# A change to a kernel

A Trainium2 kernel in raw Bass. Each change is traced through the code before it is run; then its result is given, and at the end why.

## The inputs

From the reference program:

~~~python
D_MODEL = 1024
BATCH = 1
SEQ = 128
DEPTH = 2
DEC_BATCH = 1
DEC_SEQ = 256
PAST_LEN = 128
GRID_W = 64
Q_BLOCK = 128
RET_CHUNK = 128
ROPE_BASE = 10000.0
EPS = 1e-6
MLA_HEADS = 8
MLA_NOPE = 64
MLA_ROPE = 32
MLA_V = 64
MLA_Q_LORA = 384
MLA_KV_LORA = 256
GQA_HEADS = 8
GQA_KV_HEADS = 2
GQA_HD = 64
RET_HEADS = 4
RET_DK = 64
RET_DV = 128
DIFF_HEADS = 4
DIFF_D = 64
DIFF_DV = 128
N_BRANCH = 4
BRANCH_W = 512
N_EXPERTS = 32
TOP_K = 4
N_GROUPS = 4
TOPK_GROUPS = 2
EXPERT_FF = 256
SHARED_FF = 256
ROUTE_SCALE = 2.5
IN_COLS = (MLA_Q_LORA + MLA_KV_LORA + MLA_ROPE
           + (GQA_HEADS + 2 * GQA_KV_HEADS) * GQA_HD
           + RET_HEADS * (2 * RET_DK + 2 * RET_DV)
           + DIFF_HEADS * (4 * DIFF_D + DIFF_DV)
           + N_BRANCH * D_MODEL)
kernel_name = "hybrid_diffusion_prefix_trunk_step"
~~~

The reference program's inputs, by name, type and shape:

~~~text
x_prompt: float32 [1, 128, 1024]
x_sample: float32 [1, 256, 1024]
cache_mla_ckv: float32 [1, 2, 128, 256]
cache_mla_kpe: float32 [1, 2, 128, 32]
cache_gqa_k: float32 [1, 2, 128, 2, 64]
cache_gqa_v: float32 [1, 2, 128, 2, 64]
cache_diff_k: float32 [1, 2, 128, 4, 2, 64]
cache_diff_v: float32 [1, 2, 128, 4, 128]
state_ret: float32 [1, 2, 2, 4, 64, 128]
c: float32 [1, 1024]
c_ctx: float32 [1024]
w_mod: float32 [2, 1024, 6144]
b_mod: float32 [2, 6144]
g_pre1: float32 [2, 1024]
g_post1: float32 [2, 1024]
g_pre2: float32 [2, 1024]
g_post2: float32 [2, 1024]
w_in: float32 [2, 1024, 8608]
g_mla_q: float32 [2, 384]
w_mla_uq: float32 [2, 384, 768]
g_mla_kv: float32 [2, 256]
w_mla_ukv: float32 [2, 256, 1024]
g_gqa_q: float32 [2, 64]
g_gqa_k: float32 [2, 64]
ret_decay: float32 [2, 2, 4]
g_ret: float32 [2, 512]
diff_lambda: float32 [2, 4, 64]
g_diff: float32 [2, 128]
w_br: float32 [2, 4, 512, 1024]
w_out: float32 [2, 1024, 1024]
w_router: float32 [2, 1024, 32]
b_router: float32 [2, 32]
w_exp_gu: float32 [2, 32, 1024, 512]
w_exp_down: float32 [2, 32, 256, 1024]
w_sh_gu: float32 [2, 1024, 512]
w_sh_down: float32 [2, 256, 1024]
~~~

## The kernel

This version passes the check below. Parts that the changes do not touch are left out, as marked.

~~~python
import math
from contextlib import ExitStack
import numpy as np
import concourse.bass as bass
from concourse import mybir
P = 128
D = 1024
KD = D // P
T = 3
DEPTH = 2
F32 = mybir.dt.float32
U32 = mybir.dt.uint32
ALU = mybir.AluOpType
ACT = mybir.ActivationFunctionType
AX = mybir.AxisListType.X
EPS = 1e-6
C = 512
Q_LORA, KV_LORA, M_ROPE, M_NOPE, M_V, M_HEADS = 384, 256, 32, 64, 64, 8
M_HD = M_NOPE + M_ROPE
HALF = M_HEADS // 2
HD, G_HEADS, G_KV = 64, 8, 2
R_HEADS, R_DK, R_DV = 4, 64, 128
F_HEADS, F_DV = 4, 128
# ... lines 24 to 28 left out
SEG = {}
_at = 0
for _name, _n in (("cq", Q_LORA), ("ckv", KV_LORA + M_ROPE), ("gq", G_HEADS * HD), ("gkv", 2 * G_KV * HD),
                  ("rqk", 2 * R_HEADS * R_DK), ("rv", R_HEADS * R_DV), ("rg", R_HEADS * R_DV),
                  ("dq", F_HEADS * 2 * HD), ("dk", F_HEADS * 2 * HD), ("dv", F_HEADS * F_DV)):
    SEG[_name] = (_at, _n)
    _at += _n
ZC = _at
SEGS = list(SEG)
Z_CQ, Z_CKV, Z_KPE = 0, Q_LORA, Q_LORA + KV_LORA
Z_GQ, Z_GK = SEG["gq"][0], SEG["gkv"][0]
Z_GV = Z_GK + G_KV * HD
Z_RQ = SEG["rqk"][0]
Z_RK = Z_RQ + R_HEADS * R_DK
# ... lines 43 to 50 stand in the diff
    GAIN[_name] = slice(_at, _at + _n)
    _at += _n
GAINS = _at
K_ID, K_DF, K_DB, K_MF, K_MB, K_C64 = 0, 128, 256, 384, 512, 640
K_S64, K_C32, K_S32, K_POS, K_IOTA, K_N = 768, 896, 960, 1024, 1028, 1060
RANK_COLS = NE * NE
def constants():
# ... lines 58 to 65 left out
    for d, at_c, at_s in ((64, K_C64, K_S64), (32, K_C32, K_S32)):
# ... lines 67 to 70 left out
        for a, pos in enumerate((n // 64, n % 64)):
# ... lines 72 to 78 left out
    k[:, K_POS:K_POS + 4] = np.stack([p + 1, P - p, P - 1 - p, p], 1)
# ... lines 80 to 86 left out
class PsumJobs:
    def __init__(self):
        self.number, self.taker, self.rank, self.banks, self.before = {}, {}, {}, {}, {}
        self.taken = {"act": 0, "dve": 0}
        self.last = {}
    def add(self, key, taker, bank=None):
        assert key not in self.number
# ... lines 94 to 96 left out
        self.rank[key] = self.taken[taker]
        self.banks[key] = self.number[key] % 8 if bank is None else bank
        self.before[key] = self.last.get(self.banks[key])
# ... lines 100 to 102 left out
    def bank(self, key):
        return self.banks[key]
# ... lines 105 to 211 left out
STEP = (("xt0", "act"), ("xt1", "dve"), ("gu", "dve"), ("aT", "act"), ("y0", "act"), ("y1", "dve"))
TURN_JOBS, TURN_TAKEN = 2 * len(STEP), 6
JOBS = plan_jobs()
# ... lines 215 to 230 left out
def trunk(nc, a):
    J = JOBS
    with ExitStack() as ctx:
        def sb(name, n, parts=P):
            return ctx.enter_context(nc.sbuf_tensor(name, [parts, n], F32))
        const = sb("const", K_N)
        x = sb("x", T * D)
        hT = sb("hT", KD * T * P)
        zf = sb("zf", 13824)
        W = sb("W", SLOTS * SLOT)
        silT = sb("silT", KD * 2)
        gains = sb("gains", GAINS)
# ... lines 243 to 247 left out
        lamv = sb("lamv", 8)
        rdec = sb("rdec", 8)
        small = sb("small", 64)
        mu = sb("mu", 12)
        rrec = sb("rrec", 8)
        stat = sb("stat", 36)
        rs = sb("rs", 36)
        dec = sb("dec", 32)
# ... lines 256 to 259 left out
        kT = sb("kT", 2 * 4 * 4 * P)
# ... lines 261 to 269 left out
        c_dv = sb("c_dv", F_HEADS * F_DV)
        state0 = sb("state0", R_HEADS * R_DV)
        kdup = sb("kdup", 4 * G_KV * 2 * HD)
        rtmp = sb("rtmp", (G_HEADS + G_KV) * HD)
        psum = ctx.enter_context(nc.psum_tensor("psum", [P, 8, C], F32))
        names = ["psum_filled", "act_emptied", "dve_emptied", "params_in", "bmod_in",
                 "x_squared", "var_ready", "head_rs", "earlier_in", "root_ready", "xn_ready", "modT_ready",
                 "gp_ready", "dve_link", "act_link", "pool_link", "cq_ready", "ckv_ready",
                 "gqa_ready", "kdup_ready", "diff_roped", "qm_roped", "km_ready", "max_ready",
# ... lines 279 to 285 stand in the diff
        sems = [nc.alloc_semaphore(n) for n in names + landed_names]
        S = dict(zip(names + landed_names, sems))
        const_in = nc.alloc_semaphore("const_in")
        silc_in = nc.alloc_semaphore("silc_in")
# ... lines 290 to 293 left out
        def cview(at, n):
            return const[:, at:at + n]
# ... lines 296 to 308 left out
        kTv = kT[:, :].rearrange("p (s b n) -> p s b n", s=2, b=4)
        rsv = rs[:, :].rearrange("p (t n) -> p t n", t=T)
        statv = stat[:, :].rearrange("p (t n) -> p t n", t=T)
        kdv = kdup[:, :].rearrange("p (t k c d) -> p t k c d", t=4, k=G_KV, c=2)
        cqT = kT[:, 2048:2048 + 3 * T * P].rearrange("p (k n) -> p k n", k=3)
        ckvT = qT[:, 1536:1536 + 2 * 4 * P].rearrange("p (k n) -> p k n", k=2)
        qfb = vm[:, 0:T * R_HEADS * 2 * R_DK].rearrange("p (t h f d) -> p t h f d", t=T, h=R_HEADS, f=2)
        kfb = km[:, :].rearrange("p (t h f d) -> p t h f d", t=T, h=R_HEADS, f=2)
        qfbT = kTv[:, 0].rearrange("p b n -> p (b n)")[:, 0:4 * T * P].rearrange("p (h n) -> p h n", h=4)
        state1 = kTv[:, 0].rearrange("p b n -> p (b n)")[:, 1536:2048].rearrange("p (h v) -> p h v", h=R_HEADS)
        state2 = vm[:, 1536:2048].rearrange("p (h v) -> p h v", h=R_HEADS)
        state0v = state0[:, :].rearrange("p (h v) -> p h v", h=R_HEADS)
        state_ctx = c_dk
        mask = kdup[:, 0:512].rearrange("p (h n) -> p h n", h=R_HEADS)
        AT = [r.rearrange("p (h n) -> p h n", h=R_HEADS) for r in (PTb[:, 0:512], Pb[:, 0:512], Pb[:, 512:1024])]
        maskb = kdup[:, 512:1024].rearrange("p (h n) -> p h n", h=R_HEADS)
# ... lines 325 to 329 left out
        merged = z[:, :, Z_MERGED:Z_MERGED + D]
# ... lines 331 to 352 left out
        before = earlier.rearrange("p (i j) -> p i j", i=NE)
# ... lines 354 to 370 left out
        def bank(key, n=C, parts=slice(0, P)):
            return psum[parts, J.bank(key), 0:n]
# ... lines 373 to 380 left out
        def in_turn(turn, e, name):
            order = [(i, n) for i in range(2) for n, _ in STEP]
            at = order.index((e, name))
            taker = dict(STEP)[name]
            rank = sum(dict(STEP)[n] == taker for _, n in order[:at + 1])
# ... lines 386 to 389 left out
        def job_emptied(turn, e, name, less=0):
            _, sem, n = in_turn(turn, e, name)
# ... lines 392 to 400 left out
            def link(ins):
                n[0] += 1
                ins.then_inc(sem, 1)
                eng.wait_ge(sem, n[0])
# ... lines 405 to 437 left out
        def out_cols(g, h, t):
            if g in ("ma", "mb"):
                h = h + (HALF if g == "mb" else 0)
                return z[:, t, Z_CQ + M_V * h:Z_CQ + M_V * (h + 1)]
            if g == "g":
                return z[:, t, Z_GQ + HD * h:Z_GQ + HD * (h + 1)]
            return z[:, t, Z_DQ + F_DV * h:Z_DQ + F_DV * (h + 1)]
        with nc.Block() as block:
            @block.sync
            def _(sp):
                sp.dma_start(const[:, :], a["consts"]).then_inc(const_in, 16)
# ... lines 449 to 454 left out
            def _(act):
# ... lines 456 to 459 left out
                act.dma_start(a["y_slots"].rearrange("(p i) n -> p i n", i=NT)[:, NE:, :],
                              vm[:, None, 0:D].to_broadcast([P, NT - NE, D])).then_inc(zeros_out, 16)
            @block.vector
            def _(dve):
                nc.vector.memset(vm[:, 0:D], 0.0).then_inc(zeros_ready, 1)
        with nc.Fori(0, DEPTH) as l:
            with nc.Block() as block:
                @block.sync
                def _(sp):
                    def source(key):
# ... lines 470 to 472 left out
                        if kind == "z":
                            at, n = SEG[key[1]]
                            return rows(a["w_in"], l)[:, at:at + n], KD, n
                        if kind == "gl":
                            at = ZC + key[1] * D + key[2] * C
# ... lines 478 to 535 left out
                def _(pool):
# ... lines 537 to 543 left out
                    for n, at in enumerate((2 * D, 5 * D)):
                        pool.dma_start(a["gate_rows"][n], modrow[:, at:at + D]).then_inc(S["gates_out"], 16)
# ... lines 546 to 549 left out
                    pool.dma_start(row("diff_k"), z[:, 0, Z_DK:Z_DK + 512]).then_inc(S["cache_out"], 16)
# ... lines 551 to 554 left out
                    link(nc.gpsimd.tensor_tensor(qk, qk, rsv[:, :, 2:2 + heads, None].to_broadcast([P, T, heads, HD]), ALU.mult))
                    for g, h0, h1 in (("gq", 0, G_HEADS), ("gk", G_HEADS, heads)):
                        gain = gains[:, None, None, GAIN[g]].to_broadcast([P, T, h1 - h0, HD])
# ... lines 558 to 561 left out
                    for t in (1, 2):
                        link(rope(nc.gpsimd, link, t, qk[:, t], rtmp[:, :], heads, HD, K_C64, K_S64))
# ... lines 564 to 570 left out
                    for t in (1, 2):
                        for at in (Z_DQ, Z_DK):
                            ins = rope(nc.gpsimd, link, t, z[:, t, at:at + 512].rearrange("p (h d) -> p h d", d=HD), rtmp[:, :],
                                       2 * F_HEADS, HD, K_C64, K_S64)
                            if (t, at) != (2, Z_DK):
                                link(ins)
                    ins.then_inc(S["diff_roped"], 1)
                    pool.wait_ge(*emptied(("KV", 0)))
                    for r in range(2):
# ... lines 580 to 585 stand in the diff
                        pool.dma_start(gpost, spread(rows(a["g_post1" if n == 0 else "g_post2"], l))).then_inc(S["gates_in"], 16)
                    pool.wait_ge(*filled(("R", T - 1)))
                    nc.gpsimd.memset(ones, 1.0).then_inc(S["ones_ready"], 1)
                    pool.wait_ge(*filled(("mgT", 0)))
# ... lines 590 to 629 left out
                def _(act):
# ... lines 631 to 634 left out
                    for n, name in enumerate(("g_pre1", "g_pre2")):
                        dma(gpre[:, n * KD:(n + 1) * KD], rows(a[name], l).rearrange("(k p) -> p k", p=P), scattered=True)
                    for g, name in (("q", "g_mla_q"), ("kv", "g_mla_kv"), ("gq", "g_gqa_q"), ("gk", "g_gqa_k"),
                                    ("ret", "g_ret"), ("diff", "g_diff")):
                        dma(gains[:, GAIN[g]], spread(rows(a[name], l)))
                    dma(lamp[:, :], spread(rows(a["diff_lambda"], l).rearrange("a b -> (a b)")))
                    dma(lamv[:, 6:8], rows(a["lam_init"], l))
# ... lines 642 to 653 left out
                    def square_rows(v, junk_rows, sem):
                        for t in range(T):
                            nc.scalar.activation(junk_rows[:, t], v[:, t], ACT.Square,
                                                 accum_out=stat[:, t:t + 1]).then_inc(S[sem], 1)
                    def root(n, site):
                        act.wait_ge(S["var_ready"], site + 1)
                        nc.scalar.activation(rs[:, 0:n], stat[:, 0:n], ACT.Sqrt).then_inc(S["root_ready"], 1)
                    square_rows(xv, junk, "x_squared")
                    root(T, 0)
                    def modulated(name, n):
                        for k in range(KD):
                            act.wait_ge(*filled((name, k)))
                            for v, cols in ((0, slice(0, P)), (1, slice(P, T * P))):
                                ins = nc.scalar.activation(hTv[:, k, cols], psum[:, J.bank((name, k)), cols], ACT.Identity,
                                                           scale=modTv[:, 2 * n + 1, k, v:v + 1], bias=modTv[:, 2 * n, k, v:v + 1])
# ... lines 669 to 674 stand in the diff
                        for t in range(T):
# ... lines 676 to 697 stand in the diff
                            if i < len(m):
                                key = m[i]
                                n = P * len(keys_of(key[2]))
# ... lines 701 to 703 left out
                                if i >= 4:
                                    act.wait_ge(*emptied(("O",) + m[i - 4]))
                                nc.scalar.activation(Pb[:, (i % 3) * 384:(i % 3) * 384 + n], bank(("S",) + key, n), ACT.Exp,
                                                     bias=nmax[:, i % 4:i % 4 + 1], scale=1.0,
                                                     accum_out=rsum[:, i % 4:i % 4 + 1]).then_inc(S["act_emptied"], 1)
                            if 2 <= i < len(m) + 2 and J.taker[("PT",) + m[i - 2]] == "act":
                                empty_turned(i - 2, m)
                    def empty_turned(i, m):
# ... lines 712 to 714 left out
                        if i >= 2:
                            act.wait_ge(*filled(("O",) + m[i - 2]))
                        nc.scalar.activation(PTb[:, (i % 2) * 384:(i % 2) * 384 + n], bank(key, n),
                                             ACT.Copy).then_inc(S["act_emptied"], 1)
                    for c, g in enumerate(("ma", "mb")):
                        for t in range(T):
# ... lines 721 to 723 left out
                            nc.scalar.activation(qmv[:, t], bank(("qm", c, t), 384).rearrange("p (h d) -> p h d", h=HALF),
                                                 ACT.Copy).then_inc(S["act_emptied"], 1)
                        for h in range(HALF):
# ... lines 727 to 729 left out
                            nc.scalar.activation(qTv[0:M_HD, c, h, :], bank(("mqT", c, h), 384, slice(0, M_HD)), ACT.Copy,
                                                 scale=M_HD ** -0.5).then_inc(S["act_emptied"], 1)
                        softmax_maps(g)
                    for b in range(4):
                        act.wait_ge(*filled(("gqT", b)))
                        nc.scalar.activation(qTv[:, 0, b, :], bank(("gqT", b), 384), ACT.Copy,
                                             scale=HD ** -0.5).then_inc(S["act_emptied"], 1)
                    softmax_maps("g")
                    act.wait_ge(*filled(("gkT", 1)))
                    for h in range(R_HEADS):
                        nc.scalar.activation(mask[:, h], cview(K_DF, P), ACT.Exp, scale=small[:, 32 + h:33 + h])
                        ins = nc.scalar.activation(maskb[:, h], cview(K_DB, P), ACT.Exp, scale=small[:, 36 + h:37 + h])
                    ins.then_inc(S["masks_raw"], 1)
                    for b in range(4):
                        act.wait_ge(*filled(("dqT", b)))
                        nc.scalar.activation(qTv[:, 1, b, :], bank(("dqT", b), 384), ACT.Copy,
                                             scale=HD ** -0.5).then_inc(S["act_emptied"], 1)
                    m = MAPS["d"]
                    for i in range(len(m) + 2):
                        if i < len(m):
                            n = P * len(keys_of(m[i][2]))
                            for w in range(2):
# ... lines 752 to 758 left out
                                nc.scalar.activation(Pb[:, s * 384:s * 384 + n], bank((("S1", "S2")[w],) + m[i], n), ACT.Exp,
                                                     bias=nmax[:, r:r + 1], scale=1.0,
                                                     accum_out=rsum[:, r:r + 1]).then_inc(S["act_emptied"], 1)
                        if 1 <= i < len(m) + 1:
                            empty_turned(i - 1, m)
# ... lines 764 to 770 stand in the diff
                    for b in range(2):
                        act.wait_ge(*filled(("rkT", b)))
                        nc.scalar.activation(qTv[:, 0, 2 + b, :], bank(("rkT", b), 384), ACT.Copy).then_inc(S["act_emptied"], 1)
                    for h in range(R_HEADS):
                        act.wait_ge(*filled(("qfbT", h)))
# ... lines 776 to 782 stand in the diff
                        for c in range(2):
                            for t in range(T):
                                i = (n * 2 + c) * T + t
# ... lines 786 to 793 stand in the diff
                        nc.scalar.activation(hTv[:, k, :], bank(("mgT", k), 384), ACT.Copy).then_inc(S["act_emptied"], 1)
                    for c in range(2):
                        for t in range(T):
                            act.wait_ge(*filled(("out", c, t)))
                            nc.scalar.activation(m_row[:, t, c * C:(c + 1) * C], bank(("out", c, t)), ACT.Copy).then_inc(S["act_emptied"], 1)
                    act.wait_ge(*emptied(("out", 1, T - 1)))
                    square_rows(m_row, merged, "x_squared")
                    root(T, 3)
                    act.wait_ge(S["x_ready"], 1)
                    square_rows(xv, cmpj, "x_squared")
                    root(T, 4)
                    modulated("h2", 1)
                    for t in range(T):
                        act.wait_ge(*filled(("hrow", t, 1)))
                        nc.scalar.activation(xn2[:, t, C:], bank(("hrow", t, 1)), ACT.Copy).then_inc(S["act_emptied"], 1)
                    act.wait_ge(*filled(("route",)))
                    nc.scalar.activation(rt[:, R_EXP], bank(("route",), T * NE).rearrange("p (t e) -> p t e", t=T), ACT.Exp,
                                         scale=-1.0).then_inc(S["act_emptied"], 1)
# ... lines 812 to 816 left out
                    for t in range(T + 1):
# ... lines 818 to 820 left out
                        if t:
                            act.wait_ge(*filled(("aT", "s", t - 1)))
                            nc.scalar.activation(aT[:, (t - 1) % 2].rearrange("p f n -> p (f n)"), bank(("aT", "s", t - 1), FF),
                                                 ACT.Copy).then_inc(S["act_emptied"], 1)
                    for i in range(2):
                        act.wait_ge(*filled(("xt", i, 0)))
                        nc.scalar.activation(xT[:, i, 0:4].rearrange("p k n -> p (k n)"), psum[:, BANK_XT, :], ACT.Copy).then_inc(S["act_emptied"], 1)
                    act.wait_ge(*filled(("gu", 0)))
                    nc.scalar.activation(silu[:, 0, :], psum[:, BANK_GU, 0:FF], ACT.Silu).then_inc(S["silu_ready"], 1)
                    turns = turns_of(act)
                    def steps(turn, last=False):
                        for e in range(2):
                            less = LESS["filled"][e] if last else 0
                            if not last:
                                act.wait_ge(*job_filled(turn, e, "xt0"))
                                nc.scalar.activation(xT[:, e, 0:4].rearrange("p k n -> p (k n)"), psum[:, BANK_XT, :],
                                                     ACT.Copy).then_inc(S["act_emptied"], 1)
                            if not (last and e == 1):
                                act.wait_ge(*job_filled(turn, e, "gu", 2 if last else 0))
                                nc.scalar.activation(silu[:, 1 - e, :], psum[:, BANK_GU + 1 - e, 0:FF], ACT.Silu).then_inc(S["silu_ready"], 1)
                            act.wait_ge(*job_filled(turn, e, "aT", less))
                            nc.scalar.activation(aT[:, e].rearrange("p f n -> p (f n)"), psum[:, BANK_AT, 0:FF],
                                                 ACT.Copy).then_inc(S["act_emptied"], 1)
                            act.wait_ge(*job_filled(turn, e, "y0", less))
                            act.wait_ge(S[f"y_written{e}"], turn * 16 + 16)
                            nc.scalar.activation(yrow[:, e, 0:C], psum[:, BANK_Y, :], ACT.Copy).then_inc(S["act_emptied"], 1)
# ... lines 847 to 853 left out
                def _(dve):
                    V = nc.vector
                    link = linker(dve, S["dve_link"])
                    def variance(at, n, count, site):
                        V.tensor_scalar(stat[:, at:at + n], stat[:, at:at + n], 1.0 / count, EPS, ALU.mult,
                                        ALU.add).then_inc(S["var_ready"], 1)
                        one_over_root(n, site)
                    def one_over_root(n, site):
                        dve.wait_ge(S["root_ready"], site + 1)
# ... lines 863 to 865 left out
                        V.tensor_copy(dst, src).then_inc(S["dve_emptied"], 1)
# ... lines 867 to 883 left out
                    V.scalar_tensor_tensor(small[:, 0:8], rdec[:, :], -1.0, rdec[:, :], ALU.mult, ALU.max).then_inc(S["absx_ready"], 1)
                    dve.wait_ge(S["expx_ready"], 1)
                    V.tensor_scalar(small[:, 16:24], small[:, 8:16], 1.0, None, ALU.add).then_inc(S["u_ready"], 1)
                    dve.wait_ge(S["u_ready"], 1)
# ... lines 888 to 890 left out
                    dve.wait_ge(S["ln_ready"], 1)
                    link(V.tensor_tensor(small[:, 40:48], small[:, 40:48], small[:, 24:32], ALU.add))
                    V.scalar_tensor_tensor(small[:, 32:40], rdec[:, :], 0.0, small[:, 40:48], ALU.min, ALU.subtract).then_inc(S["lg_ready"], 1)
                    lp = lamp[:, :].rearrange("p (q c d) -> p q c d", q=2, c=2)
                    link(V.tensor_tensor(lp[:, :, 0], lp[:, :, 0], lp[:, :, 1], ALU.mult))
                    V.tensor_reduce(lamv[:, 0:2], lp[:, :, 0], AX, ALU.add).then_inc(S["lam_dots"], 1)
                    dve.wait_ge(S["lam_exps"], 1)
# ... lines 898 to 900 left out
                    link(V.tensor_scalar(gains[:, GAIN["diff"]], gains[:, GAIN["diff"]], lamv[:, 7:8], None, ALU.mult))
                    dve.wait_ge(S["dec_ready"], 1)
# ... lines 903 to 918 left out
                    ins.then_inc(S["var_ready"], 1)
                    dve.wait_ge(S["root_ready"], 2)
                    V.reciprocal(rs[:, 0:36], rs[:, 0:36]).then_inc(S["head_rs"], 1)
# ... lines 922 to 946 left out
                    def softmax_maps(g):
                        m = MAPS[g]
                        for i in range(len(m) + 3):
                            if i < len(m):
                                largest(("S",) + m[i])
                            if 2 <= i < len(m) + 2 and J.taker[("PT",) + m[i - 2]] == "dve":
                                n = P * len(keys_of(m[i - 2][2]))
                                if i >= 4:
                                    dve.wait_ge(*filled(("O",) + m[i - 4]))
                                s = (i - 2) % 2
                                empty(("PT",) + m[i - 2], PTb[:, s * 384:s * 384 + n], bank(("PT",) + m[i - 2], n))
                            if i >= 3:
# ... lines 959 to 961 left out
                                dve.wait_ge(*filled(("O",) + key))
                                V.tensor_scalar(out_cols(*key), bank(("O",) + key, HD), rrec[:, s:s + 1], None,
                                                ALU.mult).then_inc(S["dve_emptied"], 1)
# ... lines 965 to 971 left out
                            V.tensor_copy(vmv[:, kt, c * HALF:(c + 1) * HALF, :], both[:, :, M_NOPE:]).then_inc(S["dve_emptied"], 1)
# ... lines 973 to 987 left out
                    for dst, at, q in ((qfb, Z_RQ, 0), (kfb, Z_RK, 2)):
                        src = z[:, :, at:at + R_HEADS * R_DK].rearrange("p t (h d) -> p t h d", h=R_HEADS)
                        for f in range(2):
                            decay = dec[:, None, 4 * (q + f):4 * (q + f) + 4, None].to_broadcast([P, T, R_HEADS, R_DK])
                            ins = V.tensor_tensor(dst[:, :, :, f, :], src, decay, ALU.mult)
                    ins.then_inc(S["qkfb_ready"], 1)
                    chunk = dec[:, 16:20, None].to_broadcast([P, R_HEADS, R_DV])
                    dve.wait_ge(S["masks_raw"], 1)
                    link(V.tensor_tensor(mask, mask, const[:, None, K_MF:K_MF + P].to_broadcast([P, R_HEADS, P]), ALU.mult))
                    link(V.tensor_tensor(maskb, maskb, const[:, None, K_MB:K_MB + P].to_broadcast([P, R_HEADS, P]), ALU.mult))
# ... lines 998 to 1002 left out
                    def difference(i):
# ... lines 1004 to 1007 left out
                        link(V.reciprocal(rrec[:, r:r + 2], rsum[:, r:r + 2]))
                        link(V.tensor_scalar(rrec[:, r + 1:r + 2], rrec[:, r + 1:r + 2], lamv[:, 5:6], None, ALU.mult))
                        link(V.tensor_scalar(p2, p2, rrec[:, r + 1:r + 2], None, ALU.mult))
                        V.scalar_tensor_tensor(p1, p1, rrec[:, r:r + 1], p2, ALU.mult, ALU.add).then_inc(S["pd_ready"], 1)
# ... lines 1012 to 1021 left out
                    V.tensor_tensor(state2[0:64], state1[0:64], psum[0:64, J.bank(("KV", 1)), :].rearrange("p (h v) -> p h v", h=R_HEADS),
                                    ALU.add).then_inc(S["dve_emptied"], 1)
                    dve.wait_ge(*filled(("KV", 2)))
                    V.tensor_tensor(state1[64:128], state1[64:128], psum[64:128, J.bank(("KV", 2)), :].rearrange("p (h v) -> p h v", h=R_HEADS),
                                    ALU.add).then_inc(S["dve_emptied"], 1)
                    dve.wait_ge(*emptied(("KV", 2)))
                    V.tensor_copy(state1[0:64], state0v[0:64]).then_inc(S["state_ready"], 1)
                    for t in range(T):
                        for odd in range(2):
                            key = ("A", t, odd)
# ... lines 1032 to 1058 stand in the diff
                        for c in range(2):
                            for t in range(T):
                                i = GATES.index((n, c, t))
                                dst = merged[:, t, c * C:(c + 1) * C]
                                dve.wait_ge(*emptied(("gl", n, c, t)))
                                dve.wait_ge(*filled(("br", n, c, t)))
                                V.tensor_tensor(dst if n == 0 else gtmp, bank(("br", n, c, t)), gs[i % 2],
                                                ALU.mult).then_inc(S["dve_emptied"], 1)
# ... lines 1067 to 1073 stand in the diff
                        dve.wait_ge(S["gates_in"], 48 * (n + 1))
                        for v in range(2):
                            ins = V.tensor_tensor(gp[:, v], gp[:, v], gpost, ALU.mult)
                        link(ins)
                        dve.wait_ge(S["x_squared"], T * (2 if n == 0 else 4))
                        variance(0, T, D, site)
                        for t in range(T):
                            ins = V.scalar_tensor_tensor(rows_m[:, t], rows_m[:, t], rs[:, t:t + 1], gp[:, min(t, 1)], ALU.mult, ALU.mult)
# ... lines 1082 to 1086 left out
                    variance(0, T, D, 4)
                    for t in range(T):
                        ins = V.tensor_scalar(xn2[:, t], xv[:, t], rs[:, t:t + 1], None, ALU.mult)
# ... lines 1090 to 1094 left out
                    link(V.reciprocal(rt[:, R_SC], rt[:, R_SC]))
                    link(V.tensor_tensor(rt[:, R_SEL], rt[:, R_SC], brt[:, None, :].to_broadcast([P, T, NE]), ALU.add))
# ... lines 1097 to 1104 left out
                    def rank(v, dst, n):
                        c1, c2 = cmp1[:, :, 0:n, 0:n], cmp2[:, :, 0:n, 0:n]
                        vj, vi = v[:, :, None, :].to_broadcast([P, T, n, n]), v[:, :, :, None].to_broadcast([P, T, n, n])
                        link(V.tensor_tensor(c2, vj, vi, ALU.is_equal))
                        link(V.tensor_tensor(c2, c2, before[:, None, 0:n, 0:n].to_broadcast([P, T, n, n]), ALU.mult))
                        link(V.tensor_tensor(c1, vj, vi, ALU.is_gt))
                        link(V.tensor_tensor(c1, c1, c2, ALU.add))
                        link(V.tensor_reduce(dst, c1, AX, ALU.add))
# ... lines 1113 to 1124 left out
                    V.tensor_scalar(chosen, rt[:, R_RANK], float(TOPK), None, ALU.is_lt).then_inc(S["chosen_ready"], 1)
# ... lines 1126 to 1131 left out
                    def product(gu, s, n):
                        dve.wait_ge(S["silu_ready"], n)
                        V.tensor_tensor(av[:, s], psum[:, gu, FF:2 * FF], silu[:, s], ALU.mult).then_inc(S["dve_emptied"], 1)
# ... lines 1135 to 1147 left out
                    V.scalar_tensor_tensor(row_more, counts[:, T], float(P), row_base, ALU.is_gt, ALU.add).then_inc(S["dve_emptied"], 1)
# ... lines 1149 to 1194 left out
                    def steps(turn, last=False):
                        for e in range(2):
                            less = LESS["filled"][e] if last else 0
                            if not last:
                                dve.wait_ge(*job_filled(turn, e, "xt1"))
                                V.tensor_copy(xT[:, e, 4:8].rearrange("p k n -> p (k n)"), psum[:, BANK_XT + 1, :]).then_inc(S["dve_emptied"], 1)
# ... lines 1201 to 1204 left out
                            V.tensor_copy(yrow[:, e, C:], psum[:, BANK_Y + 1, :]).then_inc(S["dve_emptied"], 1)
# ... lines 1206 to 1215 left out
                def _(pe):
                    def bank_free(key):
                        if J.before[key] is not None:
                            pe.wait_ge(*emptied(J.before[key]))
# ... lines 1220 to 1231 left out
                                                     for k in range(k_tiles)]).then_inc(S["psum_filled"], 1)
# ... lines 1233 to 1277 left out
                    def weigh_values(mp, s):
# ... lines 1279 to 1282 left out
                        multiply(key, bank(key, F_DV if g == "d" else HD),
                                 [(PTb[:, s * 384 + b * P:s * 384 + (b + 1) * P], values(g, h, kt))
                                  for b, kt in enumerate(keys_of(t))]).then_inc(S["psum_filled"], 1)
# ... lines 1286 to 1323 left out
                    for i in range(len(m) + 2):
                        if i < len(m):
                            _, h, t = m[i]
# ... lines 1327 to 1340 left out
                    for b in range(2):
                        turn_rows(("rqT", b), [z[:, t, Z_RQ + b * P:Z_RQ + (b + 1) * P] for t in range(T)])
# ... lines 1343 to 1345 left out
                    for h in range(R_HEADS):
                        turn_rows(("qfbT", h), [qfb[:, t, h].rearrange("p f d -> p (f d)") for t in range(T)])
                    def retained(t, h):
                        return z[:, t, Z_RV + h * R_DV:Z_RV + (h + 1) * R_DV]
                    def part(key, h):
                        return psum[:, J.bank(key), h * P:(h + 1) * P]
                    for t in range(T):
                        bank_free(("KV", t))
                        for h in range(R_HEADS):
# ... lines 1355 to 1365 left out
                    pe.wait_ge(*emptied(("qfbT", R_HEADS - 1)))
                    pe.wait_ge(S["state_ready"], 1)
                    for t in range(T):
                        bank_free(("R", t))
                        pe.wait_ge(*emptied(("A", t, 1)))
                        for h in range(R_HEADS):
                            pairs = [(AT[t][:, h, :], retained(t, h))]
                            if t:
                                pairs.append((qfbT[:, h, t * P:(t + 1) * P], (state1, state2)[t - 1][:, h, :]))
# ... lines 1375 to 1381 stand in the diff
                            pe.wait_ge(*landed(("gl", n, c)))
                            pe.wait_ge(*landed(("br", n, c)))
                            for t in range(T):
# ... lines 1385 to 1388 left out
                    pe.wait_ge(S["merged_ready"], 1)
                    for k in range(KD):
                        turn_rows(("mgT", k), [merged[:, t, k * P:(k + 1) * P] for t in range(T)])
# ... lines 1392 to 1405 left out
                    for t in range(T):
                        ins = multiply(("route",), psum[:, J.bank(("route",)), t * NE:(t + 1) * NE],
                                       [(hTv[:, k, t * P:(t + 1) * P], wr[:, k * NE:(k + 1) * NE]) for k in range(KD)])
                    ins.then_inc(S["psum_filled"], 1)
                    def turn_product(dst, s):
                        for f in range(2):
                            ins = nc.tensor.transpose(psum[:, dst, f * P:(f + 1) * P], av[:, s, f * P:(f + 1) * P], ident)
                        ins.then_inc(S["psum_filled"], 1)
                    def down(dst, s, w, c):
                        multiply(None, psum[:, dst, :], [(aT[:, s, f, :], expert_dn(w)[:, f, c * C:(c + 1) * C]) for f in range(2)]
# ... lines 1416 to 1462 left out
                    pe.wait_ge(S["act_emptied"], J.taken["act"])
                    pe.wait_ge(S["dve_emptied"], J.taken["dve"])
# ... lines 1465 to 1496 left out
        with nc.Block() as block:
            @block.sync
            def _(sp):
# ... lines 1500 to 1517 left out
    arrays.update(consts=consts, earlier=earlier, lam_init=lam_init, no_tokens=no_tokens)
# ... lines 1519 to 1527 left out
~~~

## The check

Each version is built for the chip and then run in the instruction-level simulator with its race detector on. The run must end, and the outputs must be finite and agree with the reference within bounds. A version can fail by a data race, a semaphore race, a deadlock, NaN or inf, wrong values, a read of memory that it has not written, or a refusal by the build. The simulator fills memory that was never written with NaN and refuses most reads of bytes that still belong to an earlier tile.

## Change 1, to the kernel above

~~~diff
--- before.py
+++ after.py
@@ -43,8 +43,8 @@
 Z_RV, Z_RG = SEG["rv"][0], SEG["rg"][0]
 Z_DQ, Z_DK, Z_DV = SEG["dq"][0], SEG["dk"][0], SEG["dv"][0]
 OUT_COLS = [Z_CQ, Z_GQ, Z_RQ, Z_DQ]
-Z_MERGED = Z_RV
-Z_M = Z_DQ
+Z_MERGED = Z_DK
+Z_M = Z_RV
 GAIN = {}
 _at = 0
 for _name, _n in (("q", Q_LORA), ("kv", KV_LORA), ("gq", HD), ("gk", HD), ("ret", R_HEADS * R_DV), ("diff", F_DV)):
@@ -279,7 +279,7 @@
                  "pd_ready", "lam_ready", "absx_ready", "expx_ready", "u_ready", "ln_ready", "lg_ready",
                  "dec_ready", "qkfb_ready", "masks_raw", "mask_ready", "state_ready", "state_out", "ro_ready",
                  "do_ready", "gate_ready", "merged_ready", "m_squared", "x_ready", "chosen_ready", "slots_ready", "ones_ready", "gathers", "sp_steps", "table_reset", "slots_out", "table_in", "rows_out", "tables_ready", "summed", "silu_ready",
-                 "lam_dots", "lam_exps", "head_normed"]
+                 "lam_dots", "lam_exps", "head_normed", "mean_ready", "ret_squared", "branch_rs"]
         names += ["gates_out", "gates_in", "cache_out"] + [f"{n}{i}" for n in ("x_landed", "y_written", "index_copied") for i in range(2)]
         names += [f"y_landed{i}" for i in range(6)]
         landed_names = [f"w_landed{i}" for i in range(SLOTS)] + ["gu_landed0", "gu_landed1", "dn_landed0", "dn_landed1"]
@@ -580,6 +580,19 @@
                         so = out["state_ret"][0][bass.ds(l, 1)].rearrange("o r h k v -> (o r) k h v")[r]
                         pool.dma_start(so, state_ctx[64 * r:64 * r + 64, :].rearrange("p (h v) -> p h v", h=R_HEADS)
                                        ).then_inc(S["cache_out"], 16)
+                    def head_rows(at):
+                        return z[:, :, at:at + 512].rearrange("p t (h d) -> p t h d", d=128)
+                    def of_heads(v):
+                        return v.rearrange("p (t h) -> p t h", t=T)[:, :, :, None].to_broadcast([P, T, 4, 128])
+                    ro, do, rr = head_rows(Z_RQ), head_rows(Z_DQ), z[:, :, Z_RQ:Z_RQ + 512]
+                    pool.wait_ge(S["branch_rs"], 1)
+                    link(nc.gpsimd.tensor_tensor(ro, ro, of_heads(mu[:, :]), ALU.add))
+                    link(nc.gpsimd.tensor_tensor(ro, ro, of_heads(rs[:, 0:12]), ALU.mult))
+                    link(nc.gpsimd.tensor_tensor(rr, rr, gains[:, None, GAIN["ret"]].to_broadcast([P, T, 512]), ALU.mult))
+                    nc.gpsimd.tensor_tensor(rr, rr, z[:, :, Z_RG:Z_RG + 512], ALU.mult).then_inc(S["head_normed"], 1)
+                    link(nc.gpsimd.tensor_tensor(do, do, of_heads(rs[:, 12:24]), ALU.mult))
+                    nc.gpsimd.tensor_tensor(do, do, gains[:, None, None, GAIN["diff"]].to_broadcast([P, T, 4, 128]), ALU.mult
+                                            ).then_inc(S["head_normed"], 1)
                     def fetch_gates(n):
                         for v in range(2):
                             pool.dma_start(gp[:, v, :], spread(a["gate_rows"][n, v])).then_inc(S["gates_in"], 16)
@@ -669,6 +682,22 @@
                             ins.then_inc(S["act_emptied"], 1)
                     act.wait_ge(S["modT_ready"], 1)
                     modulated("h1", 0)
+                    def decays():
+                        act.wait_ge(S["absx_ready"], 1)
+                        nc.scalar.activation(small[:, 8:16], small[:, 0:8], ACT.Exp, scale=-1.0).then_inc(S["expx_ready"], 1)
+                        act.wait_ge(S["u_ready"], 1)
+                        nc.scalar.activation(small[:, 24:32], small[:, 16:24], ACT.Ln).then_inc(S["ln_ready"], 1)
+                        act.wait_ge(S["lg_ready"], 1)
+                        for q in range(4):
+                            f = q % 2
+                            nc.scalar.activation(dec[:, 4 * q:4 * q + 4], small[:, 32 + 4 * f:36 + 4 * f], ACT.Exp,
+                                                 scale=const[:, K_POS + q:K_POS + q + 1])
+                        for f in range(2):
+                            ins = nc.scalar.activation(dec[64 * f:64 * f + 64, 16:20], small[64 * f:64 * f + 64, 32 + 4 * f:36 + 4 * f],
+                                                       ACT.Exp, scale=float(P))
+                        ins.then_inc(S["dec_ready"], 1)
+                        act.wait_ge(S["lam_dots"], 1)
+                        nc.scalar.activation(lamv[:, 2:4], lamv[:, 0:2], ACT.Exp).then_inc(S["lam_exps"], 1)
                     act.wait_ge(S["gates_out"], 32)
                     for s in SEGS:
                         at, n = SEG[s]
@@ -676,22 +705,10 @@
                             act.wait_ge(*filled(("z", s, t)))
                             nc.scalar.activation(z[:, t, at:at + n], bank(("z", s, t), n),
                                                  ACT.Silu if s == "rg" else ACT.Copy).then_inc(S["act_emptied"], 1)
-                    act.wait_ge(S["absx_ready"], 1)
-                    nc.scalar.activation(small[:, 8:16], small[:, 0:8], ACT.Exp, scale=-1.0).then_inc(S["expx_ready"], 1)
-                    act.wait_ge(S["u_ready"], 1)
-                    nc.scalar.activation(small[:, 24:32], small[:, 16:24], ACT.Ln).then_inc(S["ln_ready"], 1)
-                    act.wait_ge(S["lg_ready"], 1)
-                    for q in range(4):
-                        f = q % 2
-                        nc.scalar.activation(dec[:, 4 * q:4 * q + 4], small[:, 32 + 4 * f:36 + 4 * f], ACT.Exp,
-                                             scale=const[:, K_POS + q:K_POS + q + 1])
-                    for f in range(2):
-                        ins = nc.scalar.activation(dec[64 * f:64 * f + 64, 16:20], small[64 * f:64 * f + 64, 32 + 4 * f:36 + 4 * f],
-                                                   ACT.Exp, scale=float(P))
-                    ins.then_inc(S["dec_ready"], 1)
-                    act.wait_ge(S["lam_dots"], 1)
-                    nc.scalar.activation(lamv[:, 2:4], lamv[:, 0:2], ACT.Exp).then_inc(S["lam_exps"], 1)
-                    root(36, 1)
+                        if s == "gq":
+                            decays()
+                        if s == "rv":
+                            root(36, 1)
                     def softmax_maps(g):
                         m = MAPS[g]
                         for i in range(len(m) + 3):
@@ -764,7 +781,12 @@
                         if i >= 2:
                             key = m[i - 2]
                             act.wait_ge(*filled(("O",) + key))
-                            nc.scalar.activation(out_cols(*key), bank(("O",) + key, F_DV), ACT.Copy).then_inc(S["act_emptied"], 1)
+                            _, h, t = key
+                            nc.scalar.activation(out_cols(*key), bank(("O",) + key, F_DV), ACT.Copy)
+                            if i >= 7:
+                                act.wait_ge(S["act_emptied"], J.rank[("O",) + m[i - 7]])
+                            nc.scalar.activation(rtmp[:, (i % 5) * F_DV:(i % 5 + 1) * F_DV], bank(("O",) + key, F_DV), ACT.Square,
+                                                 accum_out=stat[:, 12 + t * 4 + h:13 + t * 4 + h]).then_inc(S["act_emptied"], 1)
                     for b in range(2):
                         act.wait_ge(*filled(("rqT", b)))
                         nc.scalar.activation(qTv[:, 0, b, :], bank(("rqT", b), 384), ACT.Copy).then_inc(S["act_emptied"], 1)
@@ -776,7 +798,17 @@
                         nc.scalar.activation(qfbT[:, h, :], bank(("qfbT", h), 384), ACT.Copy).then_inc(S["act_emptied"], 1)
                     for t in range(T):
                         act.wait_ge(*filled(("R", t)))
-                        nc.scalar.activation(z[:, t, Z_RQ:Z_RQ + 512], bank(("R", t)), ACT.Copy).then_inc(S["act_emptied"], 1)
+                        for h in range(R_HEADS):
+                            ins = nc.scalar.activation(z[:, t, Z_RQ + h * R_DV:Z_RQ + (h + 1) * R_DV],
+                                                       psum[:, J.bank(("R", t)), h * R_DV:(h + 1) * R_DV], ACT.Copy,
+                                                       accum_out=mu[:, t * 4 + h:t * 4 + h + 1])
+                        ins.then_inc(S["act_emptied"], 1)
+                    act.wait_ge(S["mean_ready"], 1)
+                    for i in range(T * R_HEADS):
+                        t, h = divmod(i, R_HEADS)
+                        ins = nc.scalar.activation(kT[:, 2048 + i * R_DV:2048 + (i + 1) * R_DV], z[:, t, Z_RQ + h * R_DV:Z_RQ + (h + 1) * R_DV],
+                                                   ACT.Square, bias=mu[:, i:i + 1], scale=1.0, accum_out=stat[:, i:i + 1])
+                    ins.then_inc(S["ret_squared"], 1)
                     dma(earlier, a["earlier"], "earlier_in")
                     root(24, 2)
                     for n in range(NBR):
@@ -786,8 +818,6 @@
                                 act.wait_ge(*filled(("gl", n, c, t)))
                                 if i >= 2:
                                     act.wait_ge(S["dve_emptied"], J.rank[("br", *GATES[i - 2])])
-                                if i < 2:
-                                    act.wait_ge(S["head_normed"], 1)
                                 nc.scalar.activation(gs[i % 2], bank(("gl", n, c, t)), ACT.Sigmoid).then_inc(S["act_emptied"], 1)
                     for k in range(1, KD, 2):
                         act.wait_ge(*filled(("mgT", k)))
@@ -1032,27 +1062,12 @@
                             dve.wait_ge(*filled(key))
                             V.tensor_tensor(AT[t][:, odd::2], bank(key, 2 * P).rearrange("p (h n) -> p h n", h=2), mask[:, odd::2],
                                             ALU.mult).then_inc(S["dve_emptied"], 1)
-                    def heads_of(at):
-                        return z[:, :, at:at + 512].rearrange("p t (h d) -> p t h d", d=128)
-                    def per_head(v):
-                        return v.rearrange("p (t h) -> p t h", t=T)
-                    ro, do = heads_of(Z_RQ), heads_of(Z_DQ)
                     dve.wait_ge(*emptied(("R", T - 1)))
-                    link(V.tensor_reduce(per_head(mu[:, :]), ro, AX, ALU.add))
-                    link(V.tensor_scalar(mu[:, :], mu[:, :], 1.0 / R_DV, None, ALU.mult))
-                    link(V.tensor_tensor(ro, ro, per_head(mu[:, :])[:, :, :, None].to_broadcast([P, T, 4, 128]), ALU.subtract))
-                    for n, v in enumerate((ro, do)):
-                        s4 = kT[:, n * 1536:(n + 1) * 1536].rearrange("p (t h d) -> p t h d", t=T, h=4)
-                        link(V.tensor_tensor(s4, v, v, ALU.mult))
-                        link(V.tensor_reduce(per_head(stat[:, 12 * n:12 * n + 12]), s4, AX, ALU.add))
-                    variance(0, 24, 128, 2)
-                    for n, v in enumerate((ro, do)):
-                        link(V.tensor_tensor(v, v, per_head(rs[:, 12 * n:12 * n + 12])[:, :, :, None].to_broadcast([P, T, 4, 128]), ALU.mult))
-                    rr = z[:, :, Z_RQ:Z_RQ + 512]
-                    link(V.tensor_tensor(rr, rr, gains[:, None, GAIN["ret"]].to_broadcast([P, T, 512]), ALU.mult))
-                    link(V.tensor_tensor(rr, rr, z[:, :, Z_RG:Z_RG + 512], ALU.mult))
-                    V.tensor_tensor(do, do, gains[:, None, None, GAIN["diff"]].to_broadcast([P, T, 4, 128]), ALU.mult).then_inc(S["head_normed"], 1)
-                    dve.wait_ge(S["head_normed"], 1)
+                    V.tensor_scalar(mu[:, :], mu[:, :], -1.0 / R_DV, None, ALU.mult).then_inc(S["mean_ready"], 1)
+                    dve.wait_ge(S["ret_squared"], 1)
+                    V.tensor_scalar(stat[:, 0:24], stat[:, 0:24], 1.0 / R_DV, EPS, ALU.mult, ALU.add).then_inc(S["var_ready"], 1)
+                    dve.wait_ge(S["root_ready"], 3)
+                    V.reciprocal(rs[:, 0:24], rs[:, 0:24]).then_inc(S["branch_rs"], 1)
                     for n in range(NBR):
                         for k in range(4):
                             empty(("oT", n, k), oT[:, k, :], bank(("oT", n, k), 384))
@@ -1067,7 +1082,7 @@
                                 dve.wait_ge(*emptied(("br", n, c, t)))
                                 if n:
                                     link(V.tensor_tensor(dst, dst, gtmp, ALU.add))
-                    V.tensor_copy(mu[:, 0:1], merged[:, 0, 0:1]).then_inc(S["merged_ready"], 1)
+                    V.tensor_copy(rrec[:, 0:1], merged[:, 0, 0:1]).then_inc(S["merged_ready"], 1)
                     for k in range(0, KD, 2):
                         empty(("mgT", k), hTv[:, k, :], bank(("mgT", k), 384))
                     def residual(rows_m, n, site):
@@ -1375,7 +1390,8 @@
                             ins = multiply(("R", t), part(("R", t), h), pairs)
                         ins.then_inc(S["psum_filled"], 1)
                     for n in range(NBR):
-                        pe.wait_ge(S["head_normed"], 1)
+                        if n >= 2:
+                            pe.wait_ge(S["head_normed"], n - 1)
                         for k in range(4):
                             turn_rows(("oT", n, k), [z[:, t, OUT_COLS[n] + k * P:OUT_COLS[n] + (k + 1) * P] for t in range(T)])
                         for c in range(2):
~~~

### Trace

1. The diff, hunk by hunk.
 - `Z_MERGED` moves to `Z_DK`, so `merged` covers dk and dv. `Z_M` moves to `Z_RV` (rv and rg).
 - New semaphores: `mean_ready`, `ret_squared`, `branch_rs`.
 - Pool takes the head norms over `z` (RQ, DQ, RG), `mu`, `rs`, `gains`, with two `head_normed` increments.
 - ACT: `decays()` moves after segment gq, `root(36, 1)` after rv.
 - ACT, diff outputs: a Square into `rtmp`, sums into `stat[12:24]`.
 - ACT, retention: Copy sums into `mu`, then Squares into `kT[2048:]` with sums in `stat[0:12]`. The `head_normed` wait before the first two sigmoids goes.
 - DVE: the long norm block becomes a scale, a variance and a reciprocal. The `merged_ready` marker writes `rrec` instead of `mu`.
 - PE: waits on `head_normed` only for n = 2 and 3.

2. Extents. The segments total 384+288+512+256+6*512 = 4512 columns. dk starts at 3488, so `merged` is 3488..4512 and ends at the row's end. rv and rg are adjacent, so `Z_RV + 1024` ends where dq begins. Both views stay in the row.

3. Who still needs dk and dv when DVE first writes `merged` (n=0)? The diff maps read them through PE. DVE reaches the gate loop after `emptied(("R", T-1))`, and R's matmuls follow the diff matmuls on PE, which the Trainium skill says start and complete in program order. The reads are over.

4. The cache DMA `row("diff_k"), z[:, 0, Z_DK:Z_DK + 512]` also reads t=0. Is it done before the new write? The `cache_out` wait is left out. The old `m_row` at `Z_DQ`, 1024 wide, also overwrote dk at t=0, so some order existed, but only before a later write. A wait on Pool ahead of `diff_roped` would cover both; a later one would not. The dv cache lines are left out too. This remains open; no printed line shows a fault.

5. Is rg safe from `m_row`? Pool reads RG in the multiply that increments `head_normed` first. PE waits for 1 at n=2, and the `out` products come after all branches through `merged_ready`. ACT writes `m_row` after `filled(("out", c, t))`. Closed. rv's last readers are R's matmuls, earlier still. The opposite case, `merged` over RG while Pool reads it, is what the move of `Z_MERGED` avoids.

6. `decays()` after gq: does DVE reach `absx_ready` without later z segments? `absx_ready` is computed from `rdec`; lines 867 to 883 before it are left out. The printed ping-pong then is absx, expx, u, ln, lg, lam_dots, lam_exps, and DVE waits `dec_ready`. The sequence inside `decays()` is the old one, with each wait matched by a DVE increment that needs only the previous ACT increment. No cycle in the printed lines.

7. `root(36, 1)` after rv waits `var_ready` 2. DVE gives it at the end of lines 903 to 918, left out. The statistics concern cq, ckv, gq and gk, all emptied before rv. If DVE waited there for the last segment it would deadlock; no printed line says so, and the head norms need nothing beyond gkv. Open, not a finding.

8. Diff outputs. At i, key is `m[i-2]` and slot i%5. i=2 uses slot 2; i=7 uses slot 2 again and waits for `J.rank[("O",) + m[0]]`; i=13, the last (12 maps), uses slot 3, whose previous use was i=8 with key m[6] = `m[13-7]`. The index is right. `rtmp` is (8+2)*64 = 640 = 5*128 columns. The waited increment is on the earlier Square itself, already issued, so ACT cannot block itself.

9. Does Pool still use `rtmp` then? Its last printed use is the diff rope ending in `diff_roped`, and a diff output cannot exist before the roped q and k were used by PE. Closed. `out_cols` Copy has no increment of its own, but the following Square carries `act_emptied` on a FIFO engine, and both merely read the same bank.

10. `stat[:, 12 + t*4 + h]` runs over 12..23 for h<4, t<3. Earlier contents were read by `root(36, 1)` on ACT, whose `root_ready` increment DVE waited for before work that ACT's later waits cover, and DVE's write preceded `var_ready` 2. Nothing printed touches the columns before DVE scales `stat[:, 0:24]`, after `ret_squared`, whose increment follows all these Squares.

11. Retention. Each t writes four `mu` columns and increments `act_emptied` once, on the last Copy, as the old count. DVE waits `emptied(("R", 2))`, multiplies by -1/128, and increments `mean_ready`. ACT waits, so its own z and mu writes are complete, then squares z + mu: z minus the mean. Junk spans `kT` 2048..3584 of 4096, clear of qfbT and state1 (0..2048). Diff keys there were last read by PE before R. Values: sum of squared deviations / 128 + EPS, as before.

12. Var and root counts: `var_ready` becomes 3, `root(24, 2)` waits 3 and gives `root_ready` 3, DVE takes the reciprocal and raises `branch_rs`. One increment per step, as the old helper did.

13. `dma(earlier, ...)` follows the Squares with no wait on `ret_squared`. If `earlier` shared `kT` 3072..3584, the DMA could overlap the last Squares. Where `earlier` lies is left out. The old scratch stopped at 3072, so the old code does not exclude it. Open.

14. Pool arithmetic: ro += mu (already negative), times rs, times gain, times RG, each linked except the last. do times rs[12:24], linked, times the diff gain. This is the old formula. Operands are SBUF only, with at most three free dims, as the earlier `rsv` broadcast. `mu` and `rs` come through `branch_rs`; RG was emptied by ACT before R, known to DVE by act_emptied. The skill's warning that Pool cores are not mutually ordered concerns other partitions; here links separate dependent steps.

15. `head_normed`: the rr multiply gives 1, the final do multiply 2, both on Pool with the second behind a link. PE n=2 waits 1, n=3 waits 2. The do multiply that starts after rr is linked only to itself, but a count of 1 cannot come from do first: Pool starts it after rr in its queue and each core serves its own share in order. OK.

16. PE n=0,1 without a wait: z at CQ and GQ were written by DVE (`dve_emptied`), and `pe.wait_ge(*emptied(("A", t, 1)))` is a later DVE count. Ordered. `oT` is written by DVE only after `branch_rs`, so after ACT's kT junk has been waited for.

17. Sigmoids without the old wait: `gs` is left out. It was evidently held back for DVE scratch in kT. ACT now passes `root(24, 2)`, which waits for `var_ready` 3, which DVE gives after `ret_squared`; so even a gs inside the junk is safe. PE readers of qfbT and state1 ended at R.

18. Could Pool block someone? It waits `branch_rs` before `fetch_gates` and `ones`. `branch_rs` needs ACT Squares, DVE and PE up to R, none of which needs those Pool jobs in printed lines. Then n=2 waits for Pool only. No cycle.

19. Late reuse: `root(T, 3)` writes `rs[0:3]` after `out`, which follows `head_normed` 2, after Pool's last read of rs. The marker in `rrec` has no reader left; using `mu` there would have met Pool's read. Each gate add is linked before the marker.

20. Weighing. Every printed new access has an order. The riskiest is `merged` over dk, closed for compute readers by `dve.wait_ge(*emptied(("R", T - 1)))` and open only for the cache DMA, followed by the `kT` junk beside `earlier`. No certain fault is found; a pass is forecast, with a race as the leading alternative.

Verdict before the run: it passes the check (chance of passing: 73 in 100).

### Result

The version passed the check.

## Why change 1 passed

A near version failed with a data race:

~~~text
RaceCondition: Single-core race (core 0)
WRITE(zf) without proper synchronization with prior op READ(zf) which is Pool instruction #54, but this WRITE is only synchronized with Pool instructions through #48.
Prior Instruction I-788 :  PL TensorTensor wait:S[pool_link]>=23 out=[dt.float32@zf_set+1440:[[13824, 128], [4512, 3], [1, 512]]] in=[dt.float32@zf_set+1440:[[13824, 128], [4512, 3], [1, 512]], dt.float32@zf_set+2464:[[13824, 128], [4512, 3], [1, 512]]] op=AluOpType.mult  update:S[head_normed]++1
[cut]
~~~

From that version to this one:

~~~diff
--- before.py
+++ after.py
@@ -44,6 +44,6 @@
 Z_DQ, Z_DK, Z_DV = SEG["dq"][0], SEG["dk"][0], SEG["dv"][0]
 OUT_COLS = [Z_CQ, Z_GQ, Z_RQ, Z_DQ]
-Z_MERGED = Z_RV
-Z_M = Z_DQ
+Z_MERGED = Z_DK
+Z_M = Z_RV
 GAIN = {}
 _at = 0
~~~

The easiest place to break is the first branch's gated product, whose `dst` lies in `merged`. This change moves the head norms to Pool and lets PE run n=0 and n=1 without `head_normed`, so DVE can write `merged` while Pool still works. `Z_MERGED = Z_DK` keeps that right: `merged` covers columns 3488 to 4511, while the Pool chain touches RQ at 1440, RG at 2464 and DQ at 2976 to 3487. Compute readers of dk and dv are finished once DVE passes `emptied(("R", T - 1))`.

The near version differs only in `Z_MERGED = Z_RV` and `Z_M = Z_DQ`. There `merged` is 1952 to 2975, and its c=1 half is RG. The message names the Pool multiply that reads 1440 and 2464 and increments `head_normed`, and a later write to `zf` ordered only through Pool instruction #48, not #54. The writer is cut off; likely it is the DVE product for n=0, c=1. In the kernel before, the norms ran on DVE itself and PE waited on `head_normed`. `Z_M` moves because `Z_DQ` plus 1024 columns would overlap the new `merged`; that mix was not run. The rule comes from the message: a write needs an order after every earlier read of the same bytes.

On a chip. No chip run of this version is shown, and a pass in the simulator leaves that open.

The trace in hindsight. The forecast was right. Step 5 decided it: "is what the move of `Z_MERGED` avoids" is the near version's race, and step 3 closes the compute reads of dk and dv.

Step 19 is false in "using `mu` there would have met Pool's read": the marker follows every n=3 product, PE waits `head_normed` 2 before n=3, and Pool's `mu` add is linked long before that, so the write was already ordered.

The pass settles, for the checker, the doubts left on unprinted lines: the dk cache DMA (step 4), the DVE wait before `var_ready` 2 (step 7) and `earlier` beside the `kT` junk (step 13). Step 6 also rested on left-out lines, and step 17's reason for the old wait was a guess.

To carry over. When work moves to another engine and the consumer's wait is relaxed for some trips, compute the column ranges of every buffer written on those trips against what the moved work still reads.
